# A change to a kernel

A Trainium2 kernel in raw Bass. Each change is traced through the code before it is run; then its result is given, and at the end why.

## The inputs

From the reference program:

~~~python
D_MODEL = 1024
BATCH = 1
SEQ = 256
DEPTH = 2
HEAD_DIM = 64
D_MIX = D_MODEL
CONV_WIDTH = D_MIX // 2
N_CONV_GROUPS = CONV_WIDTH // HEAD_DIM
ATTN_WIDTH = D_MIX - CONV_WIDTH
N_Q_HEADS = ATTN_WIDTH // HEAD_DIM
N_KV_GROUPS = 2
Q_PER_KV = N_Q_HEADS // N_KV_GROUPS
KV_WIDTH = N_KV_GROUPS * HEAD_DIM
N_GATES = 3
CMP_LEN = 32
CMP_STRIDE = 16
CMP_HIDDEN = 256
SLC_LEN = 64
SLC_TOPK = 16
WINDOW = 512
Q_CHUNK = 32
ROPE_THETA = 500000.0
ROPE_DIM = HEAD_DIM // 4
CONV_K = 3
FFN_CONV_K = 3
D_FF = 2816
ALPHA = (2.0 * DEPTH) ** 0.25
BETA = (8.0 * DEPTH) ** -0.25
NEG = -1e30
BIG = 1e9
kernel_name = 'hymba_shortconv_nsa_convffn_deepnorm'
_drawn_inputs = setup_inputs
def setup_inputs(seed: int = 0) -> dict:
    key = jax.random.key(seed)
    ks = jax.random.split(key, 20)
    _, in_cols = _in_split_points()
    nrm = lambda k, shape, s: jax.random.normal(k, shape, jnp.float32) * s
    L = DEPTH
    return {
        'x': nrm(ks[0], (BATCH, SEQ, D_MODEL), 1.0),
        'w_in': nrm(ks[1], (L, D_MODEL, in_cols), D_MODEL ** -0.5),
        'short_conv_w': nrm(ks[2], (L, CONV_K, CONV_WIDTH), CONV_K ** -0.5),
        'cmp_pe': nrm(ks[3], (L, 2, CMP_LEN, HEAD_DIM), 0.02),
        'cmp_w1': nrm(ks[4], (L, 2, CMP_LEN * HEAD_DIM, CMP_HIDDEN), (CMP_LEN * HEAD_DIM) ** -0.5),
        'cmp_b1': nrm(ks[5], (L, 2, CMP_HIDDEN), 0.01),
        'cmp_w2': nrm(ks[6], (L, 2, CMP_HIDDEN, HEAD_DIM), CMP_HIDDEN ** -0.5),
        'cmp_b2': nrm(ks[7], (L, 2, HEAD_DIM), 0.01),
        'head_norm_g': 1.0 + nrm(ks[8], (L, D_MIX), 0.02),
        'w_out': nrm(ks[9], (L, D_MIX, D_MODEL), BETA * D_MIX ** -0.5),
        'ln1_g': 1.0 + nrm(ks[10], (L, D_MODEL), 0.02),
        'ln1_b': nrm(ks[11], (L, D_MODEL), 0.01),
        'w_up': nrm(ks[12], (L, D_MODEL, 2 * D_FF), D_MODEL ** -0.5),
        'ffn_conv_w': nrm(ks[13], (L, FFN_CONV_K, 2 * D_FF), FFN_CONV_K ** -0.5),
        'ffn_conv_b': nrm(ks[14], (L, 2 * D_FF), 0.01),
        'w_down': nrm(ks[15], (L, D_FF, D_MODEL), BETA * D_FF ** -0.5),
        'ln2_g': 1.0 + nrm(ks[16], (L, D_MODEL), 0.02),
        'ln2_b': nrm(ks[17], (L, D_MODEL), 0.01),
    }
def setup_inputs(seed=0):
    import zlib
    import numpy as np
    out = dict(_drawn_inputs(seed))
    spreads = {}
    factors = {'cmp_pe': 6.867,
     'cmp_b1': 8.0,
     'cmp_b2': 7.064,
     'head_norm_g': 5.526,
     'ln1_b': 3.385,
     'ffn_conv_b': 8.0,
     'ln2_b': 3.494}
    for name, (base, spread) in spreads.items():
        noise = np.random.default_rng([zlib.crc32(name.encode()), seed]).standard_normal(out[name].shape)
        drawn = base * np.exp(spread * noise) if base else spread * noise
        out[name] = __import__('jax').numpy.asarray(drawn.astype(out[name].dtype))
    for name, factor in factors.items():
        out[name] = (out[name] * factor).astype(out[name].dtype)
    return out
~~~

## The kernel

This version passes the check below. Parts that the changes do not touch are left out, as marked.

~~~python
from contextlib import ExitStack
import concourse.bass as bass
import numpy as np
from concourse import mybir
P = 128
D_MODEL, SEQ, DEPTH, HEAD = 1024, 256, 2, 64
KT = D_MODEL // P
TT = SEQ // P
CONV_W, ATTN_W, KV_W = 512, 512, 128
NH, NG = ATTN_W // HEAD, 2
NPAIR = NH // NG
ROPE = HEAD // 4
NBLK = SEQ // 16 - 1
# ... lines 14 to 17 left out
ALPHA = (2.0 * DEPTH) ** 0.25
SCALE = HEAD ** -0.5
MASKED = -1e30
Q0, KV0, KW0, G0COL = 3 * CONV_W, 3 * CONV_W + ATTN_W, 3 * CONV_W + ATTN_W + 4 * KV_W, 3 * CONV_W + ATTN_W + 6 * KV_W
NGATE = NH * 3
# ... lines 23 to 34 left out
def shape_constants():
# ... lines 36 to 39 left out
    half = ROPE // 2
    inv_freq = (500000.0 ** (-(np.arange(half, dtype=np.float32) * 2.0 / ROPE))).astype(np.float32)
# ... lines 42 to 50 left out
    c[:, C_BM:C_BM + NH] = NPAIR * (pos % NG) + pos // NG == np.arange(NH)[None]
    c[:, C_BLK:C_BLK + 2] = (p[:, None] // HEAD == np.arange(2)[None]) / HEAD
    return c
class Chain:
    def __init__(self, eng, sem, layer, per_layer):
        self.eng, self.sem, self.base, self.per_layer, self.k = eng, sem, layer * per_layer, per_layer, 0
    def mark(self, ins):
        ins.then_inc(self.sem, 1)
        self.k += 1
    def wait(self):
        self.eng.wait_ge(self.sem, self.base + self.k)
    def close(self):
        assert self.k == self.per_layer, (self.k, self.per_layer)
def att_units():
    out = []
    for br in range(2):
        for t in range(TT):
            for g in range(NG):
                n = NPAIR // (t + 1)
                for part in range(t + 1):
                    out.append((br, t, g, range(part * n, part * n + n), t + 1))
    return out
ATT = att_units()
O_READY = [2, 6, 8, 12, 13, 14]
DVE_STEPS, POOL_STEPS = 71, 8
# ... lines 76 to 81 stand in the diff
    ALU, ACT, AX = mybir.AluOpType, mybir.ActivationFunctionType, mybir.AxisListType
    with ExitStack() as ctx:
        def sb(name, shape, dt=fp32):
            return ctx.enter_context(nc.sbuf_tensor(name, shape, dt))
        def sem(name):
            return ctx.enter_context(nc.semaphore(name))
        raw = [sb(f"raw{i}", [P, UNIT]) for i in range(RAWS)]
# ... lines 89 to 91 left out
        xh = sb("xh", [P, KT, SEQ], f32r)
        xl = sb("xl", [P, KT, SEQ], f32r)
# ... lines 94 to 99 left out
        neg_half = sb("neg_half", [P, 1])
# ... lines 101 to 105 left out
        par = sb("par", [P, 56])
        gate_w = sb("gate_w", [P, KT, NGATE])
        gate_wh = sb("gate_wh", [P, KT, NGATE], f32r)
        gate_wl = sb("gate_wl", [P, KT, NGATE], f32r)
        qkv = sb("qkv", [P, TT, 20 * HEAD])
        ln_par = qkv[:, :, :].rearrange("p t f -> p (t f)")[:, 0:2 * D_MODEL].rearrange("p (a f) -> p a f", a=2)
# ... lines 112 to 117 stand in the diff
        egateT = sb("egateT", [NGATE, SEQ])
        egate = sb("egate", [P, TT, NGATE])
        qTh = sb("qTh", [P, NPAIR, SEQ], f32r)
        qTl = sb("qTl", [P, NPAIR, SEQ], f32r)
        kTh = sb("kTh", [P, 2, SEQ], f32r)
        kTl = sb("kTl", [P, 2, SEQ], f32r)
        blocks = [part[:, :, :].rearrange("p t f -> p (t f)")[:, 480 * kv:480 * (kv + 1)]
# ... lines 125 to 130 left out
        hv = sb("hv", [P, 2, NH * NBLK])
        kcTh = sb("kcTh", [P, NG, NBLK], f32r)
        kcTl = sb("kcTl", [P, NG, NBLK], f32r)
        vbd = stage[0:NH * NBLK, :].rearrange("p (h d) -> p h d", h=NH)
# ... lines 135 to 137 left out
        cmax = sb("cmax", [P, TT * NH])
        nmax = sb("nmax", [P, 2, NPAIR])
        rsum = sb("rsum", [P, 3, TT, NH])
        coef = sb("coef", [P, 3, TT, NH])
        mstat = sb("mstat", [P, TT, NH])
        mroot = sb("mroot", [P, TT, NH])
# ... lines 144 to 156 left out
        mv = sb("mv", [P, TT, 2])
        veps = sb("veps", [P, TT])
        rstd = sb("rstd", [P, TT])
        XT_BANK, MIX_BANK, X1T_BANK, FFN_BANK = (4, 6), (4, 0), (6, 2), (0, 2)
        bank = [ctx.enter_context(nc.psum_tensor(f"bank{i}", [P, 512], fp32)) for i in range(8)]
        raw_in = [sem(f"raw_in{i}") for i in range(RAWS)]
        split_done = [sem(f"split_done{i}") for i in range(RAWS)]
        slot_free = [sem(f"slot_free{i}") for i in range(SLOTS)]
        hi_done = sem("hi_done")
        x_in, ident_in = [sem("x_in0"), sem("x_in1")], sem("ident_in")
        const_in, par_in, gate_in = sem("const_in"), sem("par_in"), sem("gate_in")
        ln_in, out_done, stage_free = sem("ln_in"), sem("out_done"), sem("stage_free")
# ... lines 169 to 174 stand in the diff
        qkT_done, qkT_copied, qkT_hi = sem("qkT_done"), sem("qkT_copied"), sem("qkT_hi")
        blocks_in, blocks_hi, blocks_lo = sem("blocks_in"), sem("blocks_hi"), sem("blocks_lo")
        hid_copied, hidT_done = sem("hid_copied"), sem("hidT_done")
        tanh_in, tanh_done, hid_ready = sem("tanh_in"), sem("tanh_done"), sem("hid_ready")
        cmp_done, kc_hi, cmp_copied = sem("cmp_done"), sem("kc_hi"), sem("cmp_copied")
        s_done, max_done, exp_done, cmp_p = sem("s_done"), sem("max_done"), sem("exp_done"), sem("cmp_p")
        pT_done, pT_copied, pv_done, o_read = sem("pT_done"), sem("pT_copied"), sem("pv_done"), sem("o_read")
        att_ss, att_root, att_ready, mixT_done = sem("att_ss"), sem("att_root"), sem("att_ready"), sem("mixT_done")
        c_copied, z_done, y_init, conv_tapped = sem("c_copied"), sem("z_done"), sem("y_init"), sem("conv_tapped")
        conv_out, sq_done, ms_used = sem("conv_out"), sem("sq_done"), sem("ms_used")
        ms_read, conv_root, roots_hi, roots_lo, bc_done, conv_norm = sem("ms_read"), sem("conv_root"), sem("roots_hi"), sem("roots_lo"), sem("bc_done"), sem("conv_norm")
        mix_hi, mix_lo, y1_done = sem("mix_hi"), sem("mix_lo"), sem("y1_done")
        ln_stats, ln_root = sem("ln_stats"), sem("ln_root")
        step_par_in, fy_init = sem("step_par_in"), sem("fy_init")
        fy_mid, fy_done = sem("fy_mid"), sem("fy_done")
        silu_done, h_done, h_hi, h_lo = sem("silu_done"), sem("h_done"), sem("h_hi"), sem("h_lo")
        y2_done = sem("y2_done")
        passed = sem("passed")
        dve_seq, pool_seq = sem("dve_seq"), sem("pool_seq")
        def raw_round(L, u, i=0):
            return L * RAW_USES[u % RAWS] + u // RAWS + 2 * i
        def slot_round(L, u, i=0):
            return L * SLOT_USES[u % SLOTS] + u // SLOTS + i
        def unit_used(eng, L, u, i=0):
            eng.wait_ge(slot_free[u % SLOTS], CREDIT + slot_round(L, u, i) + 1)
        def split_hi(act, L, u, i=0):
            act.wait_ge(raw_in[u % RAWS], 16 * (raw_round(L, u, i) + 1))
            act.wait_ge(slot_free[u % SLOTS], CREDIT + slot_round(L, u, i))
            nc.scalar.activation(ring_hi[u % SLOTS][:], raw[u % RAWS][:], ACT.Copy).then_inc(hi_done, 1)
        def split_lo(eng, L, u, i=0):
            eng.wait_ge(hi_done, L * NU + u + 6 * i + 1)
            eng.tensor_tensor(ring_lo[u % SLOTS][:], raw[u % RAWS][:], ring_hi[u % SLOTS][:].bitcast(fp32),
                              ALU.subtract).then_inc(split_done[u % RAWS], 1)
        def bcast(ap, axis, shape):
            return ap.unsqueeze(axis).to_broadcast(shape)
# ... lines 210 to 213 left out
        def _(sp):
# ... lines 215 to 226 left out
            def load_w1(L, kv):
                for half, u in enumerate(W1_U[kv]):
                    src = cmp_w1[bass.ds(L, 1), kv, P * 8 * half:P * 8 * (half + 1), :].rearrange("o (j p) n -> p (o j) n", p=P)
                    load(L, u, 0, src, to="p (k n) -> p k n", k=8)
            def load_up(L, u, i, gate, step):
                src = of(w_up, L)[:, bass.ds(D_FF * gate + step * 2 * P, 2 * P)].rearrange("(k p) n -> p k n", p=P)
                load(L, u, i, src, to="p (k n) -> p k n", k=KT)
# ... lines 234 to 239 left out
            with sp.Fori(0, DEPTH) as L:
# ... lines 241 to 274 left out
            for t in range(TT):
                for n in range(2):
                    sp.wait_ge(x_ready, 4 * DEPTH + 2 * t + n + 1)
                    cols = slice(512 * n, 512 * (n + 1))
                    sp.dma_start(out[0, P * t:P * (t + 1), cols], x_tok[:, t, cols]).then_inc(out_done, 16)
            sp.wait_ge(out_done, 16 * 2 * TT)
        @block.scalar
        def _(act):
            for free in slot_free:
                act.sem_inc(free, CREDIT)
            act.dma_start(x_tok[:, 0, :], x[0, 0:P, :]).then_inc(x_in[0], 16)
# ... lines 286 to 297 stand in the diff
                else:
                    unit_used(act, L, 1)
                nc.scalar.activation(qkv[:, t, 0:512].rearrange("p (i g d) -> p g i d", i=NPAIR, g=NG),
                                     bank[t][:].rearrange("p (g i d) -> p g i d", i=NPAIR, g=NG),
                                     ACT.Copy).then_inc(qkv_copied, 1)
            def kv_slots(t):
                return qkv[:, t, 512:1280].rearrange("p (b a f) -> p b a f", b=2, a=3)
            def copy_kv(L, t):
# ... lines 306 to 309 left out
                for b in range(2):
                    ins = nc.scalar.activation(kv_slots(t)[:, b, 0:2, :],
                                               bank[2 + t][:].rearrange("p (a b f) -> p b a f", a=2, b=2)[:, b], ACT.Copy)
                ins.then_inc(qkv_copied, 1)
            def copy_kw(L, t):
# ... lines 315 to 318 left out
                nc.scalar.activation(kv_slots(t)[:, :, 2, :], bank[4 + t][:, 0:256].rearrange("p (b f) -> p b f", b=2),
                                     ACT.Copy).then_inc(qkv_copied, 1)
            def copy_c(L, pair):
# ... lines 322 to 324 left out
                nc.scalar.activation(conv_z[:].rearrange("p c n -> p (c n)"), bank[4 + pair][:], ACT.Copy).then_inc(c_copied, 1)
            def conv_init(L, pair):
                act.wait_ge(z_done, 2 * L + pair + 1)
                for m in range(2):
                    tap = 8 + 2 * 4 + 2 * pair + m
                    ins = nc.scalar.activation(conv_y[:, m, :], conv_z[:, m, :], ACT.Copy, scale=par[:, tap:tap + 1])
# ... lines 331 to 336 left out
            def copy_hidden(L, kv):
# ... lines 338 to 340 left out
                nc.scalar.activation(hid[:], bank[2 + kv][0:NG * NBLK, 0:CMP_HID], ACT.Copy).then_inc(hid_copied, 1)
# ... lines 342 to 355 left out
            def roots_high(L, pair):
                act.wait_ge(conv_root, 2 * L + pair + 1)
                nc.scalar.activation(roots_h[:, pair].rearrange("p t (h d) -> p (t h) d", d=HEAD),
                                     bcast(croot[:, pair].rearrange("p t h -> p (t h)"), 2, [P, 4 * TT, HEAD]),
                                     ACT.Copy).then_inc(roots_hi, 1)
            def mix_high(j, dst, src):
                nc.scalar.activation(dst, src, ACT.Copy, scale=par[:, j:j + 1]).then_inc(mix_hi, 1)
            def mix_conv(L, pair):
                act.wait_ge(conv_norm, 2 * L + pair + 1)
                for j in (2 * pair, 2 * pair + 1):
                    mix_high(j, xh[:, j, :], conv_o[:, j, :])
            def ffn_step(L, s, odd, value, gate, h_user, units):
# ... lines 368 to 384 left out
                act.wait_ge(h_done, G + 1)
                if h_user:
                    unit_used(act, L, *h_user)
                nc.scalar.activation(hTh[:, odd].rearrange("p c n -> p (c n)"), y[:, 0], ACT.Copy).then_inc(h_hi, 1)
                for u in units[2:3]:
                    split_hi(act, L, *u)
# ... lines 391 to 400 stand in the diff
                nc.scalar.activation(gate_wh[:], gate_w[:], ACT.Copy).then_inc(gate_hi, 1)
                split_hi(act, L, 5)
                copy_kv(L, 0)
                copy_q(L, 1)
                split_hi(act, L, 6)
                split_hi(act, L, 7)
                copy_kv(L, 1)
                act.wait_ge(par_T, L + 1)
                for v in range(2):
                    nc.scalar.activation(
                        ffn_par[:, :, v].rearrange("p s c k -> p k s c"),
                        bank[6][:, 0:176].rearrange("p (k v s c) -> p k v s c", k=4, v=2, c=2)[:, :, v], ACT.Copy)
                nc.scalar.activation(par[:], bank[6][:, 176:232], ACT.Copy).then_inc(par_ready, 1)
# ... lines 414 to 421 left out
                for b, (dst, src) in enumerate(((qTh[:, 0:2, :], bank[6]), (qTh[:, 2:4, :], bank[7]), (kTh[:], bank[0]))):
                    act.wait_ge(qkT_done, 4 * L + b + 1)
                    nc.scalar.activation(dst.rearrange("p i n -> p (i n)"), src[:], ACT.Copy).then_inc(qkT_hi, 1)
                for kv in range(2):
                    act.wait_ge(blocks_in, 2 * L + kv + 1)
                    nc.scalar.activation(blocks_h[kv], blocks[kv], ACT.Copy).then_inc(blocks_hi, 1)
# ... lines 428 to 435 left out
                for g in range(NG):
                    rows = slice(HEAD * g, HEAD * (g + 1))
                    ins = nc.scalar.activation(kcTh[rows, g, :], bank[2][rows, 384:384 + NBLK], ACT.Copy)
# ... lines 439 to 453 left out
                flat = probs[0][:, 0:TT * NH * NBLK]
                nc.scalar.activation(flat, flat, ACT.Exp, scale=SCALE).then_inc(exp_done, 1)
                roots_high(L, 1)
                split_hi(act, L, 20)
                mix_conv(L, 1)
                for t in range(TT):
                    act.wait_ge(mixT_done, 2 * L + t + 1)
                    for j in range(4):
                        mix_high(4 + j, xh[:, 4 + j, P * t:P * (t + 1)], bank[6 + t][:, P * j:P * (j + 1)])
                act.wait_ge(pv_done, 14 * L + 14)
# ... lines 464 to 473 stand in the diff
                split_hi(act, L, 24)
                ffn_step(L, 0, 0, (19, 0), (20, 0), None, [(25, 0), (26, 0)])
                ffn_step(L, 1, 1, (21, 0), (22, 0), None, [(27, 0), (28, 0)])
                ffn_step(L, 2, 0, (23, 0), (24, 0), (25, 0), [(29, 0), (30, 0), (31, 0)])
                with act.Fori(0, (STEPS - 5) // 2) as i:
                    ffn_step(L, 2 * i + 3, 1, (26, i), (27, i), (28, i), [(32, i), (33, i), (34, i)])
                    ffn_step(L, 2 * i + 4, 0, (29, i), (30, i), (31, i), [(35, i), (36, i), (37, i)])
                last = (STEPS - 5) // 2
                ffn_step(L, STEPS - 2, 1, (26, last), (27, last), (28, last), [(NU - 2, 0), (NU - 1, 0)])
                ffn_step(L, STEPS - 1, 0, (29, last), (30, last), (31, last), [])
        @block.gpsimd
        def _(pool):
            nc.gpsimd.memset(neg_half[:], -0.5).then_inc(const_ready, 1)
            nc.gpsimd.memset(kcTl[:].bitcast(fp32), 0.0).then_inc(const_ready, 1)
# ... lines 488 to 502 stand in the diff
                                      ffn_par[:, bass.ds(s, 1)].rearrange("p o v c k -> p (o v c k)"))\
                    .then_inc(step_par_in, 1)
            def next_params(L, s, odd):
                pool.wait_ge(fy_done, FY_CREDIT + 2 * (L * STEPS + s) + 2)
# ... lines 507 to 513 stand in the diff
                    split_lo(nc.gpsimd, L, u)
                conv_root_of(L, 1, chain)
# ... lines 516 to 529 stand in the diff
                    next_params(L, s, s % 2)
                    for u in (26 + 3 * s, 27 + 3 * s)[:2 * (s < 2)]:
                        split_lo(nc.gpsimd, L, u)
                with pool.Fori(0, (STEPS - 5) // 2) as i:
                    for odd in range(2):
# ... lines 535 to 544 stand in the diff
            dve.wait_ge(x_in[0], 16)
            dve.sem_inc(x_ready, 2)
            dve.wait_ge(ident_in, 16)
            V.tensor_copy(ident_b[:], ident).then_inc(masks_ready, 1)
            V.tensor_copy(ident_r[:], ident).then_inc(masks_ready, 1)
            dve.wait_ge(const_in, 16)
            V.tensor_copy(cmask_b[:], cst[:, C_CM:C_CM + P]).then_inc(masks_ready, 1)
            dve.wait_ge(x_in[1], 16)
# ... lines 553 to 558 stand in the diff
                    dve.wait_ge(hi, 4 * L + 2 * t + b + 1)
                    dst = slice(4 * b, 4 * b + 4), slice(P * t, P * (t + 1))
                    V.tensor_tensor(xl[:, dst[0], dst[1]], bank[banks[t] + b][:].rearrange("p (k n) -> p k n", k=4),
                                    xh[:, dst[0], dst[1]].bitcast(fp32), ALU.subtract).then_inc(lo, 1)
            def rope(L, t, chain):
                dve.wait_ge(qkv_copied, 6 * L + 5 + t)
                head = qkv[:, t, 0:14 * HEAD].rearrange("p (h d) -> p h d", d=HEAD)
# ... lines 566 to 631 left out
            def copy_pT(L, n):
# ... lines 633 to 636 left out
                rows = P if n < 12 else NH * NBLK
                V.tensor_copy(probsT[n % 2][0:rows, 0:width], bank[6 + n % 2][0:rows, 0:width]).then_inc(pT_copied, 1)
            def combine(L, og, chain):
# ... lines 640 to 649 left out
                o = bank[2][:].rearrange("p (h d) -> p h d", h=NH)
                c = bcast(coef[:, br, t, :], 2, [P, NH, HEAD])
                if og < 2:
                    ins = V.tensor_tensor(acc[:, t, :].rearrange("p (h d) -> p h d", h=NH), o, c, ALU.mult)
                    ins.then_inc(o_read, 1)
                else:
                    V.tensor_tensor(part[:, 0, :].rearrange("p (h d) -> p h d", h=NH), o, c, ALU.mult).then_inc(o_read, 1)
                    dve.wait_ge(o_read, 6 * L + og + 1)
                    chain.mark(V.tensor_tensor(acc[:, t, :], acc[:, t, :], part[:, 0, :], ALU.add))
            def head_squares(L, t, chain):
                chain.wait()
                chain.mark(V.tensor_tensor(part[:, 1, :], acc[:, t, :], acc[:, t, :], ALU.mult))
                chain.wait()
                V.tensor_reduce(mstat[:, t, :], part[:, 1, :].rearrange("p (h d) -> p h d", h=NH), AX.X, ALU.add).then_inc(att_ss, 1)
            def scale_heads(L, t):
                dve.wait_ge(att_root, 2 * L + t + 1)
                a = acc[:, t, :].rearrange("p (h d) -> p h d", h=NH)
                V.tensor_tensor(a, a, bcast(mroot[:, t, :], 2, [P, NH, HEAD]), ALU.mult).then_inc(att_ready, 1)
# ... lines 668 to 670 left out
            def roots_low(L, pair):
                dve.wait_ge(roots_hi, 2 * L + pair + 1)
                lo, hi = (a[:, pair].rearrange("p t (h d) -> p (t h) d", d=HEAD) for a in (roots_l, roots_h))
                V.tensor_tensor(lo, bcast(croot[:, pair].rearrange("p t h -> p (t h)"), 2, [P, 4 * TT, HEAD]), hi.bitcast(fp32),
                                ALU.subtract).then_inc(roots_lo, 1)
            def normalise_conv(L, pair):
                dve.wait_ge(bc_done, 2 * L + pair + 1)
                half = conv_o[:, 2 * pair:2 * pair + 2, :].rearrange("p c n -> p (c n)")
                V.tensor_tensor(half, half, bank[3][:], ALU.mult).then_inc(conv_norm, 1)
            def mix_low(j, lo, hi, src):
                V.scalar_tensor_tensor(lo, src, par[:, j:j + 1], hi.bitcast(fp32), ALU.mult, ALU.subtract).then_inc(mix_lo, 1)
            def mix_conv_low(L, pair):
                for j in (2 * pair, 2 * pair + 1):
                    dve.wait_ge(mix_hi, 12 * L + j + 1)
                    mix_low(j, xl[:, j, :], xh[:, j, :], conv_o[:, j, :])
            def residual(L, which, t, n, banks, chain):
                if t + n < 2:
                    dve.wait_ge(y1_done if which == 0 else y2_done, 2 * L + t + 1)
                else:
                    unit_used(dve, L, U_OUT + 3 if which == 0 else NU - 1)
                xt = x_tok[:, t, 512 * n:512 * (n + 1)]
                chain.mark(V.scalar_tensor_tensor(xt, xt, ALPHA, bank[banks[t] + n][:], ALU.mult, ALU.add))
                chain.wait()
                chain.mark(V.bn_stats(stats[:, t, n, :], xt))
            def layer_norm(L, which, t, ready, chain):
                chain.wait()
                settled(dve)
# ... lines 698 to 709 stand in the diff
                for back in (1, 2):
                    for v in range(2):
                        b = bank[4 + 2 * odd + v]
                        if back == 1:
                            dve.wait_ge(fy_init, 2 * G + v + 1)
                        else:
# ... lines 716 to 722 left out
                y = ffn_y[:, odd].rearrange("p v c n -> p v (c n)")
                V.tensor_tensor(y[:, 0], y[:, 0], y[:, 1], ALU.mult).then_inc(h_done, 1)
                dve.wait_ge(h_hi, G + 1)
                V.tensor_tensor(hTl[:, odd].rearrange("p c n -> p (c n)"), y[:, 0],
                                hTh[:, odd].rearrange("p c n -> p (c n)").bitcast(fp32), ALU.subtract).then_inc(h_lo, 1)
                for u in units:
# ... lines 729 to 735 stand in the diff
                dve.wait_ge(gate_hi, L + 1)
                V.tensor_tensor(gate_wl[:], gate_w[:], gate_wh[:].bitcast(fp32), ALU.subtract).then_inc(gate_lo, 1)
                split_lo(V, L, 6)
                dve.wait_ge(par_ready, L + 1)
                for t in range(TT):
                    rope(L, t, chain)
                split_lo(V, L, 9)
                for b, (dst, hi, src) in enumerate(((qTl[:, 0:2, :], qTh[:, 0:2, :], bank[6]), (qTl[:, 2:4, :], qTh[:, 2:4, :], bank[7]),
                                                    (kTl[:], kTh[:], bank[0]))):
                    dve.wait_ge(qkT_hi, 3 * L + b + 1)
                    V.tensor_tensor(dst.rearrange("p i n -> p (i n)"), src[:], hi.rearrange("p i n -> p (i n)").bitcast(fp32),
                                    ALU.subtract).then_inc(qkT_copied, 1)
                dve.wait_ge(qkT_done, 4 * L + 4)
                for kv in range(2):
                    tok = bank[1][:, 256 * kv:256 * (kv + 1)].rearrange("p (g c r) -> p r g c", g=NG, r=8)
                    for half in range(2):
                        pos = par[:, 24 + 16 * kv + 8 * half:32 + 16 * kv + 8 * half]
                        ins = V.tensor_tensor(blocks[kv][:, 8 * half:8 * half + 8, :].rearrange("p r (g c) -> p r g c", g=NG),
                                              tok[:, :, :, half:half + NBLK],
                                              pos.unsqueeze(2).unsqueeze(3).to_broadcast([P, 8, NG, NBLK]), ALU.add)
                    ins.then_inc(blocks_in, 1)
                for kv in range(2):
                    dve.wait_ge(blocks_hi, 2 * L + kv + 1)
                    V.tensor_tensor(blocks_l[kv], blocks[kv], blocks_h[kv].bitcast(fp32), ALU.subtract).then_inc(blocks_lo, 1)
# ... lines 760 to 769 left out
                for g in range(NG):
                    rows = slice(HEAD * g, HEAD * (g + 1))
                    ins = V.tensor_tensor(kcTl[rows, g, :], bank[2][rows, 384:384 + NBLK], kcTh[rows, g, :].bitcast(fp32), ALU.subtract)
                ins.then_inc(cmp_copied, 1)
                split_lo(V, L, 12)
# ... lines 775 to 779 left out
                V.tensor_tensor(vbd, bcast(bank[3][0:NH * NBLK, 384:384 + HEAD], 1, [NH * NBLK, NH, HEAD]),
                                bcast(cst[0:NH * NBLK, C_BM:C_BM + NH], 2, [NH * NBLK, NH, HEAD]), ALU.mult).then_inc(cmp_copied, 1)
# ... lines 782 to 793 left out
                flat = probs[0][:, 0:TT * NH * NBLK].rearrange("p (h c) -> p h c", c=NBLK)
                sc = probs[0][:, 0:TT * NH * NBLK].rearrange("p (t h c) -> p t h c", t=TT, h=NH)
                scores = bank[0][:, 0:TT * NH * NBLK].rearrange("p (t h c) -> p t h c", t=TT, h=NH)
                for t in range(TT):
                    ins = V.tensor_tensor(sc[:, t], scores[:, t], bcast(cst[:, C_MA + NBLK * t:C_MA + NBLK * (t + 1)], 1,
                                                                        [P, NH, NBLK]), ALU.add)
                chain.mark(ins)
                chain.wait()
                chain.mark(V.tensor_reduce(cmax[:], flat, AX.X, ALU.max))
                chain.wait()
                V.tensor_tensor(flat, flat, bcast(cmax[:], 2, [P, TT * NH, NBLK]), ALU.subtract).then_inc(max_done, 1)
# ... lines 805 to 810 left out
                for t in range(TT):
                    ins = V.tensor_tensor(sc[:, t], sc[:, t], bcast(cst[:, C_M01 + NBLK * t:C_M01 + NBLK * (t + 1)], 1,
                                                                    [P, NH, NBLK]), ALU.mult)
# ... lines 814 to 824 left out
                scale_heads(L, 0)
                scale_heads(L, 1)
                for t in range(TT):
                    dve.wait_ge(mix_hi, 12 * L + 8 + 4 * t)
                    for j in range(4):
                        tok = slice(P * t, P * (t + 1))
                        mix_low(4 + j, xl[:, 4 + j, tok], xh[:, 4 + j, tok], bank[6 + t][:, P * j:P * (j + 1)])
# ... lines 832 to 840 stand in the diff
                ffn_step(L, 1, 1, (21, 0), (22, 0), [(28, 0)])
                ffn_step(L, 2, 0, (23, 0), (24, 0), [(31, 0)])
                with dve.Fori(0, (STEPS - 5) // 2) as i:
                    ffn_step(L, 2 * i + 3, 1, (26, i), (27, i), [(34, i)])
                    ffn_step(L, 2 * i + 4, 0, (29, i), (30, i), [(37, i)])
                last = (STEPS - 5) // 2
                ffn_step(L, STEPS - 2, 1, (26, last), (27, last), [(NU - 2, 0), (NU - 1, 0)])
                ffn_step(L, STEPS - 1, 0, (29, last), (30, last), [])
                for t in range(TT):
                    for n in range(2):
                        residual(L, 1, t, n, FFN_BANK, chain)
                    layer_norm(L, 1, t, x_ready, chain)
                chain.close()
        @block.tensor
        def _(pe):
# ... lines 856 to 866 left out
            def transpose_x(L, ready, banks, t, done):
                for b in range(2):
                    pe.wait_ge(ready, 4 * L + 2 * t + b + 1)
                    for k in range(4):
                        ins = pe.transpose(bank[banks[t] + b][:, P * k:P * (k + 1)],
                                           x_tok[:, t, P * (4 * b + k):P * (4 * b + k + 1)], ident)
                    ins.then_inc(done, 1)
            def conv_unit(L, idx, part, half=None):
                u = CONV_U[idx]
                if part == 0 and half in (None, 0):
# ... lines 877 to 887 left out
                wh, wl = w_view(u, KT)
                cols = slice(P * part, P * (part + 1))
                for k in range(KT) if half is None else range(4 * half, 4 * half + 4):
                    ins = mm3(bank[4 + idx % 2][:, SEQ * part:SEQ * (part + 1)], wh[:, k, cols], wl[:, k, cols],
                              xh[:, k, :], xl[:, k, :], k == 0, k == KT - 1)
                if part and half in (None, 1):
                    free_unit(ins, u)
            def scores(L, n):
# ... lines 896 to 903 left out
                rows = slice(HEAD * g, HEAD * (g + 1))
# ... lines 905 to 919 left out
            def times_v(L, n):
# ... lines 921 to 926 left out
                v0 = (16 if br == 0 else 18) * HEAD + HEAD * g
                for j, h in enumerate(heads):
                    for b in range(kb):
                        ins = pe.matmul(bank[2][:, HEAD * (NPAIR * g + h):HEAD * (NPAIR * g + h + 1)],
                                        probsT[n % 2][:, P * (kb * j + b):P * (kb * j + b + 1)], qkv[:, b, v0:v0 + HEAD],
                                        start=(b == 0), stop=(b == kb - 1))
                ins.then_inc(pv_done, 1)
            def cmp_hidden(L, kv):
                pe.wait_ge(blocks_lo, 2 * L + kv + 1)
                for half, u in enumerate(W1_U[kv]):
                    wait_unit(L, u)
                    wh, wl = w_view(u, 8)
                    for j in range(8):
                        k = 8 * half + j
# ... lines 941 to 950 left out
            def cmp_k(L):
                pe.wait_ge(hid_ready, 2 * L + 1)
                for g in range(NG):
                    dst = bank[2][HEAD * g:HEAD * (g + 1), 384:384 + NBLK]
# ... lines 955 to 958 left out
            def cmp_v(L):
                pe.wait_ge(hid_ready, 2 * L + 2)
                dst = bank[3][0:NH * NBLK, 384:384 + HEAD]
                for h in range(2):
                    pe.matmul(dst, hv[:, h, :], w2[:, 1, h, :], start=(h == 0), stop=False)
                pe.matmul(dst, ones[0:1, 0:NH * NBLK], b2[0:1, 1, :], start=False, stop=True).then_inc(cmp_done, 1)
# ... lines 965 to 974 left out
            def transpose_cmp(L):
                pe.wait_ge(cmp_p, L + 1)
                pe.wait_ge(pT_copied, N_ATT * L + 11)
                for t in range(TT):
                    ins = pe.transpose(bank[6][0:NH * NBLK, P * t:P * (t + 1)],
                                       probs[0][:, NH * NBLK * t:NH * NBLK * (t + 1)], ident)
                ins.then_inc(pT_done, 1)
            def times_v_cmp(L, t):
# ... lines 983 to 985 left out
                pe.matmul(bank[2][:], probsT[0][0:NH * NBLK, P * t:P * (t + 1)], vbd.rearrange("p h d -> p (h d)"),
# ... lines 987 to 1007 left out
            def out_product(t, c, k):
                wh, wl = w_view(U_OUT + k // 2, 2)
                cols = slice(512 * c, 512 * (c + 1))
                return mm3(bank[MIX_BANK[t] + c][:], xh[:, k, P * t:P * (t + 1)], xl[:, k, P * t:P * (t + 1)],
                           wh[:, k % 2, cols], wl[:, k % 2, cols], k == 0, k == KT - 1)
# ... lines 1013 to 1021 left out
            def out_part(L, t, n, part):
                if t == 0 and part == 0:
                    wait_unit(L, U_OUT + n)
                k = 2 * n + part
# ... lines 1026 to 1028 left out
                if t and part:
# ... lines 1030 to 1032 left out
                out_part(L, t, n, 0)
                return out_part(L, t, n, 1)
            def up(L, s, odd, value, gate, first=False):
                G = L * STEPS + s
                for v, u in enumerate((value, gate)):
                    wait_unit(L, *u)
                    pe.wait_ge(fy_done, FY_CREDIT + 2 * (G - 2) + v + 1)
                    wh, wl = w_view(u[0], KT)
                    for part in range(2):
                        if first and v == 0:
                            pe.wait_ge(x1T_lo, 4 * L + 3 + part)
                        for c in range(2):
                            for k in range(4 * part, 4 * part + 4):
                                ins = mm3(bank[4 + 2 * odd + v][:, SEQ * c:SEQ * (c + 1)], wh[:, k, P * c:P * (c + 1)],
                                          wl[:, k, P * c:P * (c + 1)], xh[:, k, :], xl[:, k, :], k == 0 and c == 0, k == KT - 1,
                                          skip_group_check=True)
                    free_unit(ins, u[0])
            def down_product(s, odd, u, t, n, c):
                wh, wl = w_view(u, 2)
                tok, cols = slice(P * t, P * (t + 1)), slice(512 * n, 512 * (n + 1))
# ... lines 1053 to 1079 left out
            with pe.Fori(0, DEPTH) as L:
                transpose_x(L, x_ready, XT_BANK, 0, xT_done)
                for t in range(TT):
                    tok = slice(P * t, P * (t + 1))
                    for first in (0, 2):
                        for b in range(2):
                            u = first + b
                            if t == 0:
                                wait_unit(L, u)
                            if first == 0:
                                pe.wait_ge(xT_lo, 4 * L + 2 * t + b + 1)
                            wh, wl = w_view(u, 4)
                            for kk in range(4):
                                k = 4 * b + kk
                                ins = mm3(bank[first + t][:], xh[:, k, tok], xl[:, k, tok], wh[:, kk, :], wl[:, kk, :],
                                          k == 0, k == KT - 1)
                            if t:
                                free_unit(ins, u)
                            elif b:
                                ins.then_inc(proj_done, 1)
                            if t == 0 and u == 0:
                                transpose_x(L, x_ready, XT_BANK, 1, xT_done)
# ... lines 1102 to 1108 left out
                wh, wl = w_view(4, KT)
                for t in range(TT):
                    tok = slice(P * t, P * (t + 1))
                    for k in range(KT):
                        ins = mm3(bank[4 + t][:, 0:256], xh[:, k, tok], xl[:, k, tok], wh[:, k, :], wl[:, k, :], k == 0, k == KT - 1)
# ... lines 1114 to 1118 left out
                for k in range(KT):
                    ins = mm3(bank[7][0:NGATE, 0:SEQ], gate_wh[:, k, :], gate_wl[:, k, :], xh[:, k, :], xl[:, k, :],
                              k == 0, k == KT - 1)
                ins.then_inc(proj_done, 1)
                for part in range(2):
                    conv_unit(L, 0, part)
# ... lines 1125 to 1138 left out
                for m in range(2):
                    for t in range(TT):
                        col = (10 + 2 * m) * HEAD
                        ins = pe.transpose(bank[0][:, SEQ * m + P * t:SEQ * m + P * (t + 1)], qkv[:, t, col:col + P], ident)
                ins.then_inc(qkT_done, 1)
                for kv in range(2):
                    for g in range(NG):
                        col = (8 + 6 * kv + g) * HEAD
                        for t in range(TT):
                            for odd in range(2):
                                dst = 256 * kv + P * g + 64 * t
                                ins = pe.matmul(bank[1][HEAD * odd:HEAD * (odd + 1), dst:dst + 64], qkv[:, t, col:col + HEAD],
                                                ident[:, odd:P:2], start=True, stop=True)
                ins.then_inc(qkT_done, 1)
                for part in range(2):
                    conv_unit(L, 1, part)
# ... lines 1155 to 1159 left out
                for part in range(2):
                    conv_unit(L, 2, part)
# ... lines 1162 to 1165 left out
                pieces = [(idx, part, half) for idx in (3, 4, 5) for part in range(2) for half in range(2)]
# ... lines 1167 to 1202 left out
                for c in range(2):
                    for k in range(4 if c == 0 else 2, KT):
# ... lines 1205 to 1208 left out
                        if c and k == 5:
                            transpose_x(L, x1_ready, X1T_BANK, 0, x1T_done)
                    if c == 0:
                        ins.then_inc(y1_done, 1)
                transpose_x(L, x1_ready, X1T_BANK, 1, x1T_done)
# ... lines 1214 to 1243 left out
~~~

## The check

Each version is built for the chip and then run in the instruction-level simulator with its race detector on. The run must end, and the outputs must be finite and agree with the reference within bounds. A version can fail by a data race, a semaphore race, a deadlock, NaN or inf, wrong values, a read of memory that it has not written, or a refusal by the build. The simulator fills memory that was never written with NaN and refuses most reads of bytes that still belong to an earlier tile. The race detector takes semaphore waits and drains, with what follows from them, as order. Queue order serves between TensorE's matmuls and transposes, except in the row-tile case below; on another engine it does not order a compute instruction's write after an earlier compute instruction's read, whatever the distance. It also counts as data races, when nothing orders them, two engines on one PSUM bank and 32-partition quadrant, reads included; two matmuls from different row tiles of one tiling mode into one bank and quadrant; and two Pool instructions in which different Q7 cores both read or both write the same 16 partitions, the cores being counted from each operand's start partition. A wait on an engine's compute instruction covers its earlier compute instructions. Most reads of SBUF or PSUM bytes last written under another tensor's name are refused, padding included.

## Change 1, to the kernel above

~~~diff
--- before.py
+++ after.py
@@ -76,6 +76,7 @@
 CREDIT = 1
 FY_CREDIT = 4
 H_CREDIT = 2
+LN_CREDIT = 1
 def build(nc, x, w_in, short_conv_w, cmp_pe, cmp_w1, cmp_b1, cmp_w2, cmp_b2, head_norm_g, w_out, ln1_g, ln1_b,
           w_up, ffn_conv_w, ffn_conv_b, w_down, ln2_g, ln2_b, consts, out):
     fp32, f32r, bf16 = mybir.dt.float32, mybir.dt.float32r, mybir.dt.bfloat16
@@ -112,6 +113,7 @@
         work = sb("work", [P, 2048])
         acc = work[:, 0:1024].rearrange("p (t f) -> p t f", t=TT)
         part = work[:, 1024:2048].rearrange("p (t f) -> p t f", t=TT)
+        xT0 = work[:, 1024:2048].rearrange("p (k n) -> p k n", k=KT)
         ffn_y = work[:].rearrange("p (s v c n) -> p s v c n", s=2, v=2, c=2)
         w2 = sb("w2", [P, 2, 2, HEAD])
         b2 = sb("b2", [1, 2, HEAD])
@@ -169,6 +171,7 @@
         const_ready, masks_ready = sem("const_ready"), sem("masks_ready")
         par_T, par_ready, gate_hi, gate_lo = sem("par_T"), sem("par_ready"), sem("gate_hi"), sem("gate_lo")
         gates_in, gates_T = sem("gates_in"), sem("gates_T")
+        xT_copied, x1T_copied = sem("xT_copied"), sem("x1T_copied")
         x_ready, xT_done, xT_hi, xT_lo = sem("x_ready"), sem("xT_done"), sem("xT_hi"), sem("xT_lo")
         x1_ready, x1T_done, x1T_hi, x1T_lo = sem("x1_ready"), sem("x1T_done"), sem("x1T_hi"), sem("x1T_lo")
         proj_done, qkv_copied, rope_done = sem("proj_done"), sem("qkv_copied"), sem("rope_done")
@@ -286,12 +289,15 @@
             act.dma_start(ident, consts[:, C_ID:C_ID + P]).then_inc(ident_in, 16)
             act.dma_start(cst[:, P:], consts[:, P:]).then_inc(const_in, 16)
             act.dma_start(x_tok[:, 1, :], x[0, P:2 * P, :]).then_inc(x_in[1], 16)
-            def x_high(L, banks, t, done, hi):
+            def x_high(L, banks, t, done, hi, copied):
                 for b in range(2):
                     act.wait_ge(done, 4 * L + 2 * t + b + 1)
                     nc.scalar.activation(xh[:, 4 * b:4 * b + 4, P * t:P * (t + 1)],
                                          bank[banks[t] + b][:].rearrange("p (k n) -> p k n", k=4),
                                          ACT.Copy).then_inc(hi, 1)
+                    if t == 0:
+                        nc.scalar.activation(xT0[:, 4 * b:4 * b + 4, :].rearrange("p k n -> p (k n)"), bank[banks[t] + b][:],
+                                             ACT.Copy).then_inc(copied, 1)
             def copy_q(L, t):
                 if t == 0:
                     act.wait_ge(proj_done, 4 * L + 1)
@@ -391,10 +397,10 @@
             with act.Fori(0, DEPTH) as L:
                 split_hi(act, L, 0)
                 split_hi(act, L, 1)
-                x_high(L, XT_BANK, 0, xT_done, xT_hi)
+                x_high(L, XT_BANK, 0, xT_done, xT_hi, xT_copied)
                 split_hi(act, L, 2)
                 split_hi(act, L, 3)
-                x_high(L, XT_BANK, 1, xT_done, xT_hi)
+                x_high(L, XT_BANK, 1, xT_done, xT_hi, xT_copied)
                 split_hi(act, L, 4)
                 copy_q(L, 0)
                 act.wait_ge(gate_in, 16 * (L + 1))
@@ -464,10 +470,10 @@
                 act.wait_ge(rope_done, 2 * L + 2)
                 for a, w in enumerate((ln1_g, ln1_b)):
                     act.dma_start(ln_par[:, a, :], w[bass.ds(L, 1)].to_broadcast([P, D_MODEL])).then_inc(ln_in, 16)
-                x_high(L, X1T_BANK, 0, x1T_done, x1T_hi)
+                x_high(L, X1T_BANK, 0, x1T_done, x1T_hi, x1T_copied)
                 split_hi(act, L, 21)
                 split_hi(act, L, 22)
-                x_high(L, X1T_BANK, 1, x1T_done, x1T_hi)
+                x_high(L, X1T_BANK, 1, x1T_done, x1T_hi, x1T_copied)
                 for a, w in enumerate((ln2_g, ln2_b)):
                     act.dma_start(ln_par[:, a, :], w[bass.ds(L, 1)].to_broadcast([P, D_MODEL])).then_inc(ln_in, 16)
                 split_hi(act, L, 23)
@@ -488,15 +494,23 @@
             nc.gpsimd.memset(ones[:], 1.0).then_inc(const_ready, 1)
             nc.gpsimd.memset(kcTh[:].bitcast(fp32), 0.0).then_inc(const_ready, 1)
             pool.wait_ge(const_ready, 4)
-            def root(L, chain, var, eps_out, eps, mul, result, half, signal):
+            def root(chain, var, eps_out, eps, mul, result, half, signal):
                 settled(pool)
                 chain.mark(nc.gpsimd.tensor_scalar(eps_out, var, mul, eps, ALU.mult, ALU.add))
                 chain.wait()
                 nc.gpsimd.tensor_tensor(result, eps_out, half, ALU.pow).then_inc(signal, 1)
+            def x_low_0(L, copied, lo):
+                for b in range(2):
+                    pool.wait_ge(copied, 2 * L + b + 1)
+                    nc.gpsimd.tensor_tensor(xl[:, 4 * b:4 * b + 4, 0:P], xT0[:, 4 * b:4 * b + 4, :],
+                                            xh[:, 4 * b:4 * b + 4, 0:P].bitcast(fp32), ALU.subtract).then_inc(lo, 1)
+            def deviation(count, t, chain):
+                pool.wait_ge(ln_stats, count)
+                root(chain, mv[:, t, 1:2], veps[:, t:t + 1], 1e-5, 1.0, rstd[:, t:t + 1], neg_half[:, 0:1], ln_root)
             def conv_root_of(L, pair, chain):
                 pool.wait_ge(ms_read, 2 * L + pair + 1)
                 flat = [a[:, pair].rearrange("p t h -> p (t h)") for a in (cstat, croot)]
-                root(L, chain, flat[0], flat[0], 1e-6, 1.0, flat[1], neg_half[:].to_broadcast([P, 4 * TT]), conv_root)
+                root(chain, flat[0], flat[0], 1e-6, 1.0, flat[1], neg_half[:].to_broadcast([P, 4 * TT]), conv_root)
             def step_params(s, odd):
                 settled(pool)
                 nc.gpsimd.tensor_copy(step_par[:, odd].rearrange("p v c k -> p (v c k)"),
@@ -507,7 +521,10 @@
                 step_params(s + 2, odd)
             with pool.Fori(0, DEPTH) as L:
                 chain = Chain(pool, pool_seq, L, POOL_STEPS)
-                for u in (0, 2, 4, 5, 7, 8, 10, 11, 13):
+                split_lo(nc.gpsimd, L, 0)
+                x_low_0(L, xT_copied, xT_lo)
+                deviation(LN_CREDIT + 4 * L, 1, chain)
+                for u in (2, 4, 5, 7, 8, 10, 11, 13):
                     split_lo(nc.gpsimd, L, u)
                 conv_root_of(L, 0, chain)
                 for u in range(14, 19):
@@ -516,14 +533,14 @@
                 split_lo(nc.gpsimd, L, 19)
                 for t in range(TT):
                     pool.wait_ge(att_ss, 2 * L + t + 1)
-                    root(L, chain, mstat[:, t, :], mstat[:, t, :], 1e-6, 1.0 / HEAD, mroot[:, t, :], neg_half[:].to_broadcast([P, NH]), att_root)
+                    root(chain, mstat[:, t, :], mstat[:, t, :], 1e-6, 1.0 / HEAD, mroot[:, t, :], neg_half[:].to_broadcast([P, NH]), att_root)
                 split_lo(nc.gpsimd, L, 20)
                 pool.wait_ge(par_ready, L + 1)
                 for odd in range(2):
                     step_params(odd, odd)
-                for t in range(TT):
-                    pool.wait_ge(ln_stats, 4 * L + 1 + t)
-                    root(L, chain, mv[:, t, 1:2], veps[:, t:t + 1], 1e-5, 1.0, rstd[:, t:t + 1], neg_half[:, 0:1], ln_root)
+                deviation(LN_CREDIT + 4 * L + 1, 0, chain)
+                x_low_0(L, x1T_copied, x1T_lo)
+                deviation(LN_CREDIT + 4 * L + 2, 1, chain)
                 for u in range(21, 25):
                     split_lo(nc.gpsimd, L, u)
                 for s in range(3):
@@ -535,10 +552,9 @@
                         split_lo(nc.gpsimd, L, 32 + 3 * odd, i)
                         split_lo(nc.gpsimd, L, 33 + 3 * odd, i)
                         next_params(L, 2 * i + 3 + odd, 1 - odd)
-                for t in range(TT):
-                    pool.wait_ge(ln_stats, 4 * L + 3 + t)
-                    root(L, chain, mv[:, t, 1:2], veps[:, t:t + 1], 1e-5, 1.0, rstd[:, t:t + 1], neg_half[:, 0:1], ln_root)
+                deviation(LN_CREDIT + 4 * L + 3, 0, chain)
                 chain.close()
+            deviation(LN_CREDIT + 4 * DEPTH, 1, Chain(pool, pool_seq, DEPTH, POOL_STEPS))
         @block.vector
         def _(dve):
             V = nc.vector
@@ -553,6 +569,7 @@
             dve.sem_inc(x_ready, 2)
             dve.sem_inc(fy_done, FY_CREDIT)
             dve.sem_inc(h_lo, H_CREDIT)
+            V.memset(mv[:], 1.0).then_inc(ln_stats, LN_CREDIT)
             dve.wait_ge(const_ready, 4)
             def x_low(L, banks, t, hi, lo):
                 for b in range(2):
@@ -698,12 +715,12 @@
                 V.bn_aggr(mv[:, t, :], stats[:, t].rearrange("p n s -> p (n s)")).then_inc(ln_stats, 1)
                 if t == 0:
                     dve.wait_ge(ln_in, 16 * (4 * L + 2 * which + 2))
-                dve.wait_ge(ln_stats, 4 * L + 2 * which + t + 1)
+                dve.wait_ge(ln_stats, LN_CREDIT + 4 * L + 2 * which + t + 1)
                 for n in range(2):
                     xt, cols = x_tok[:, t, 512 * n:512 * (n + 1)], slice(512 * n, 512 * (n + 1))
                     chain.mark(V.scalar_tensor_tensor(xt, xt, mv[:, t, 0:1], ln_par[:, 0, cols], ALU.subtract, ALU.mult))
                     chain.wait()
-                    dve.wait_ge(ln_root, 4 * L + 2 * which + t + 1)
+                    dve.wait_ge(ln_root, LN_CREDIT + 4 * L + 2 * which + t + 1)
                     V.scalar_tensor_tensor(xt, xt, rstd[:, t:t + 1], ln_par[:, 1, cols], ALU.mult, ALU.add).then_inc(ready, 1)
             def ffn_step(L, s, odd, value, gate, units):
                 G = L * STEPS + s
@@ -729,7 +746,6 @@
                     split_lo(V, L, *u)
             with dve.Fori(0, DEPTH) as L:
                 chain = Chain(dve, dve_seq, L, DVE_STEPS)
-                x_low(L, XT_BANK, 0, xT_hi, xT_lo)
                 split_lo(V, L, 1)
                 x_low(L, XT_BANK, 1, xT_hi, xT_lo)
                 split_lo(V, L, 3)
@@ -832,9 +848,8 @@
                 for n in range(2):
                     residual(L, 0, 0, n, MIX_BANK, chain)
                 layer_norm(L, 0, 0, x1_ready, chain)
-                residual(L, 0, 1, 0, MIX_BANK, chain)
-                x_low(L, X1T_BANK, 0, x1T_hi, x1T_lo)
-                residual(L, 0, 1, 1, MIX_BANK, chain)
+                for n in range(2):
+                    residual(L, 0, 1, n, MIX_BANK, chain)
                 layer_norm(L, 0, 1, x1_ready, chain)
                 x_low(L, X1T_BANK, 1, x1T_hi, x1T_lo)
                 ffn_step(L, 0, 0, (19, 0), (20, 0), [(25, 0)])
~~~

### Trace

1. The diff, in order.
- `LN_CREDIT = 1` is added.
- `xT0` is a [P, 8, 128] view of `work[:, 1024:2048]`, the bytes of `part` and of `ffn_y` slot 1.
- `xT_copied` and `x1T_copied` are new semaphores.
- `x_high` gains, for t = 0, an ACT copy from PSUM to `xT0`; its four calls pass the new semaphore.
- `root` loses its unused `L`. `x_low_0` (Pool) writes `xl[..., 0:P]` and increments `xT_lo`/`x1T_lo`. `deviation` wraps the LN root.
- The Pool layer body is reordered: unit 0, `x_low_0`, the previous layer's t = 1 root; later root 0, `x_low_0`, root 1. One t = 1 root follows the loop.
- DVE sets `mv` to 1.0 and credits `ln_stats`; LN waits gain the credit; both t = 0 `x_low` calls leave DVE.

2. Operand legality. Pool now reads `xT0` and `xh` and writes `xl`, all SBUF. The Trainium skill's PSUM page says GpSimd cannot touch PSUM, which the ACT copy respects. Shapes: each `xT0` half is [P, 4, 128], flattened to 512, matching one bank. Legal.

3. Who else owns the `xT0` bytes? All views share the name `work`. At the start of layer 1, ACT writes after `xT_done`, which follows `x_ready` from DVE's `layer_norm(L, 1, 0, ...)`, after every `ffn_step` on DVE. In the middle, ACT writes after `x1T_done`, which follows `x1_ready`, after DVE's `combine` and `head_squares`. ACT's two copies at b = 0 and b = 1 go to disjoint halves. Later, `blocks` is written after `qkT_done`, behind the projections; ffn step 1 follows PE's wait `x1T_lo >= 4L+4`, whose four increments include both of Pool's. Those ends close.

4. LN counts. The memset brings `ln_stats` to 1. Layer 0 `bn_aggr` makes 2, 3, 4, 5. Pool waits 1 (the dummy root), 2, 3, 4, then 5 at layer 1's start, then 6, 7, 8, and 9 after the loop. `ln_root`: the dummy gives 1; DVE waits 2, 3, 4, 5 in layer 0 and 6 to 9 in layer 1. Each matches its root. Chain marks per layer: two conv, two attention and four deviations make 8 = `POOL_STEPS`. After the loop the base is 16 and the wait is for 17. The dummy root reads 1.0 in `mv` and gives a finite `rstd`.

5. Can moving the t = 1 root of `layer_norm(L, 1, 1, ...)` into the next trip deadlock? DVE at the end of layer 0 waits `ln_root >= 5`. Pool first needs unit 0's `hi_done` and `xT_copied >= 3` and 4. ACT's copies need `xT_done` 5 and 6, hence `x_ready` 5 and 6, which DVE produced for t = 0 already. Units 0 and 1 wait for splits and frees of the previous layer, which precede this point. No printed edge returns to the blocked DVE instruction.

6. Now `x1T_lo` has two incrementing engines. Could PE's `pe.wait_ge(x1T_lo, 4 * L + 3 + part)` at 4L+3 be met by Pool's first plus DVE's two? DVE's t = 1 `x_low` comes after `layer_norm(L, 0, 1, ...)`, which waits `ln_root >= LN_CREDIT + 4L + 2`. That increment is Pool's `deviation(LN_CREDIT + 4 * L + 2, 1, chain)`, placed after `x_low_0`, and a wait on an engine's compute instruction covers its earlier compute instructions. So both Pool increments precede DVE's; the value 4L+3 has one meaning.

7. The same question for `xT_lo`. PE: `pe.wait_ge(xT_lo, 4 * L + 2 * t + b + 1)`. In layer 1, DVE reaches its `x_low(..., 1, ...)` only after `layer_norm(0, 1, 1, ...)` has waited for `ln_root >= 5`, whose root stands after layer 1's `x_low_0` on Pool. Ordered.

8. Layer 0, where no earlier layer norm has run. The second `x_ready` credit comes from `dve.wait_ge(x_in[1], 16)` and `dve.sem_inc(x_ready, 2)`; no wait on `ln_root` stands there or in DVE's first lines `split_lo(V, L, 1)` and `x_low(L, XT_BANK, 1, ...)`. PE trip t = 0, u = 0: it waits `xT_lo >= 1`, which is Pool b = 0, multiplies, and issues `transpose_x(..., 1, xT_done)` into banks 6 and 7. That raises `xT_done` to 3; ACT's `x_high` for t = 1 raises `xT_hi` to 3; DVE subtracts and increments `xT_lo`. Meanwhile Pool's b = 1 subtraction has waited only for `xT_copied >= 2`, and may be unfinished.

9. Does anything order Pool's b = 1 increment before DVE's t = 1, b = 0 increment? ACT does `split_hi` of 2 and 3 between. The index strides (six units per trip, two raw rounds, one slot round) indicate three raw buffers and six slots, so unit 3 reuses raw 0, split by Pool's unit 0, which stands before `x_low_0`; units 2 and 3 use fresh slots. The ACT copies order `xT_copied` before `x_high` for t = 1, but that covers neither Pool's start nor its finish. `split_lo(V, L, 1)` waits on ACT's `hi_done`. Unit 1's `wait_unit` on PE concerns DVE's split and stands after the transposes. None reaches the Pool instruction's completion.

10. Consequence. PE's next wait, t = 0, b = 1, is `xT_lo >= 2`. It can be met by Pool b = 1 or by DVE t = 1, b = 0, different increments that nothing orders. In the second case PE reads `xl[:, 4:8, 0:P]` before Pool has written it. Before the change both halves came from DVE, in its one stream.

11. PSUM, briefly: `xT0` copies run on ACT in the same banks as `x_high`, and Pool's `xT_lo` implies the copies are done. `mv` is set before any `bn_aggr`, and Pool's `ln_stats >= 1` covers it.

12. Weighing: counts, space aliasing and the deferred root close. The layer-0 `xT_lo` ambiguity is structural and met at the first projection; timing may well let Pool land first, so values may be right, yet the two increments stay unordered. The underlying unordered read of `xl` is a data race too, but it arises through the ambiguous semaphore wait, so a semaphore race is the forecast.

Verdict before the run: it fails with a semaphore race (chance of passing: 8 in 100).

### Result

The version failed with a semaphore race.

~~~text
SemaphoreRace: DVE (I-1489) increments semaphore 135:xT_lo from 2 to 3 and is not ordered after PE (I-2423)'s wait for it >= 2, which can be met by Pool (I-1171) (incremented it to 2) and also by this update: on hardware the wait may pass after either.
~~~

## Trying a fix

Steps 8 to 10 found this: PE (I-2423) waits `xT_lo >= 2`, and Pool (I-1171) or DVE (I-1489) may supply that increment. DVE must count both Pool increments before its own. One DVE wait supplies this for every later PE wait; `x1T_lo` already has that order through `ln_root`.

~~~diff
--- before.py
+++ after.py
@@ -748,4 +748,5 @@
                 chain = Chain(dve, dve_seq, L, DVE_STEPS)
                 split_lo(V, L, 1)
+                dve.wait_ge(xT_lo, 4 * L + 2)
                 x_low(L, XT_BANK, 1, xT_hi, xT_lo)
                 split_lo(V, L, 3)
~~~

DVE's increments to 4L+3 and 4L+4 now follow both Pool increments, so they follow every increment that PE's waits for 4L+1 and 4L+2 count. The new wait closes no visible cycle: Pool needs unit 0 and ACT's t = 0 copies, which need only earlier DVE work. In layer 1 the `ln_root` wait already implied it. What remains is a second fault in left-out lines, such as reuse of `work` or the early dummy root. Chance of passing: 82 in 100.

The patched version passed the check.

The pass bears out the cause in the simulator; the patched version was not run on a chip. The patch cures the fault: the shared `xT_lo` needs this order, though DVE's t = 1 subtraction uses nothing that Pool wrote. In layer 0 it gives up their overlap. Another place to mend is PE's wait, with one semaphore for each t. The "second fault" that the forecast says "remains" did not show in this check.

## Why change 1 failed

The settled rule for a wait for at least a count decides: an increment that the wait did not count is safe when it is ordered after the wait, or after the increments that the wait counted. In layer 0 DVE's first t = 1 increment was ordered after neither. Before the change both `x_low` calls stood on DVE, one stream in program order.

A chip can be harmed: by the code, PE could read `xl[:, 4:8, 0:P]` before Pool writes it. How often that happens was not run.

The trace in hindsight. The forecast was right. Step 10 decided it, on the path in steps 8 and 9. Step 9's "three raw buffers and six slots" is inferred from index strides, since the constants are left out; the message settles that nothing orders the pair. Steps 6 and 7 hold: the t = 1 root stands after `x_low_0` on Pool, so `x1T_lo` and layer 1's `xT_lo` keep one meaning, and the patched version needed no edit for `x1T_lo`. The unordered `xl` read of step 12 is the same fault, and the patched version has it no longer.

To carry over. When part of a counted stream moves to another engine while the semaphore stays shared, check for each intermediate wait, the first loop trip included, that every increment which the wait does not count is ordered after that wait or after the increments that it counts. An order supplied by a previous iteration's work is absent in the first.
